# A change to a kernel

A Trainium2 kernel in raw Bass. Each change is traced through the code before it is run; then its result is given, and at the end why.

## The inputs

From the reference program:

~~~python
D_MODEL = 1024
BATCH = 1
SEQ = 1024
DEPTH = 1
DEC_BATCH = 8
DEC_SEQ = 1
PAST_LEN = 2048
PAGE_SIZE = 128
HEAD_DIM = 64
N_Q_HEADS = 8
N_KV_HEADS = 2
GQA_GROUP = N_Q_HEADS // N_KV_HEADS
ATTN_WIDTH = N_Q_HEADS * HEAD_DIM
KV_WIDTH = N_KV_HEADS * HEAD_DIM
WINDOW = 128
ROT_DIM = HEAD_DIM // 4
ROPE_THETA = 500000.0
N_REC_HEADS = 4
REC_DK = 128
REC_DV = 128
REC_WIDTH = N_REC_HEADS * REC_DK
REC_VWIDTH = N_REC_HEADS * REC_DV
REC_CHUNK = 64
MIX_WIDTH = ATTN_WIDTH + REC_VWIDTH
IN_SIZES = (ATTN_WIDTH, KV_WIDTH, KV_WIDTH, REC_WIDTH, REC_WIDTH, REC_VWIDTH, REC_VWIDTH)
IN_WIDTH = sum(IN_SIZES)
SPLIT_POINTS = tuple(int(s) for s in np.cumsum(IN_SIZES)[:-1])
D_FF = -(-8 * D_MODEL // (3 * 256)) * 256
EPS = 1e-6
kernel_name = 'hymba_swa_sink_hgrn2_decode_step'
F32 = jnp.float32
_drawn_inputs = setup_inputs
def setup_inputs(seed: int = 0) -> dict:
    key = jax.random.key(seed)
    ks = jax.random.split(key, 20)
    w_keep = min(WINDOW, PAST_LEN)
    nrm = jax.random.normal
    return {
        'x_prompt': nrm(ks[0], (BATCH, SEQ, D_MODEL), F32),
        'x_sample': nrm(ks[1], (DEC_BATCH, DEC_SEQ, D_MODEL), F32),
        'cache_k_win': nrm(ks[2], (DEPTH, DEC_BATCH, w_keep, N_KV_HEADS, HEAD_DIM), F32),
        'cache_v_win': nrm(ks[3], (DEPTH, DEC_BATCH, w_keep, N_KV_HEADS, HEAD_DIM), F32),
        'state_hgrn': 0.5 * nrm(ks[4], (DEPTH, DEC_BATCH, N_REC_HEADS, REC_DK, REC_DV), F32),
        'w_in': nrm(ks[5], (DEPTH, D_MODEL, IN_WIDTH), F32) * D_MODEL ** -0.5,
        'w_out': nrm(ks[6], (DEPTH, MIX_WIDTH, D_MODEL), F32) * MIX_WIDTH ** -0.5,
        'w_gate': nrm(ks[7], (DEPTH, D_MODEL, D_FF), F32) * D_MODEL ** -0.5,
        'w_up': nrm(ks[8], (DEPTH, D_MODEL, D_FF), F32) * D_MODEL ** -0.5,
        'w_down': nrm(ks[9], (DEPTH, D_FF, D_MODEL), F32) * D_FF ** -0.5,
        'norm_pre_mix': 1.0 + 0.02 * nrm(ks[10], (DEPTH, D_MODEL), F32),
        'norm_post_mix': 1.0 + 0.02 * nrm(ks[11], (DEPTH, D_MODEL), F32),
        'norm_pre_ffn': 1.0 + 0.02 * nrm(ks[12], (DEPTH, D_MODEL), F32),
        'norm_post_ffn': 1.0 + 0.02 * nrm(ks[13], (DEPTH, D_MODEL), F32),
        'attn_sinks': nrm(ks[14], (DEPTH, N_Q_HEADS), F32),
        'rec_lb': 0.5 * nrm(ks[15], (DEPTH + 1, REC_WIDTH), F32),
        'rec_out_norm': 1.0 + 0.02 * nrm(ks[16], (DEPTH, N_REC_HEADS, REC_DV), F32),
    }
def setup_inputs(seed=0):
    import zlib
    import numpy as np
    out = dict(_drawn_inputs(seed))
    spreads = {}
    factors = {'norm_post_mix': 3.39,
     'norm_pre_ffn': 3.478,
     'norm_post_ffn': 4.751,
     'attn_sinks': 3.609,
     'rec_out_norm': 3.352}
    for name, (base, spread) in spreads.items():
        noise = np.random.default_rng([zlib.crc32(name.encode()), seed]).standard_normal(out[name].shape)
        drawn = base * np.exp(spread * noise) if base else spread * noise
        out[name] = __import__('jax').numpy.asarray(drawn.astype(out[name].dtype))
    for name, factor in factors.items():
        out[name] = (out[name] * factor).astype(out[name].dtype)
    return out
~~~

## The kernel

This version passes the check below. Parts that the changes do not touch are left out, as marked.

~~~python
import math
import numpy as np
import concourse.bass as bass
from concourse import mybir
F32 = mybir.dt.float32
F32R = mybir.dt.float32r
U8 = mybir.dt.uint8
ALU = mybir.AluOpType
ACT = mybir.ActivationFunctionType
AX = mybir.AxisListType
P = 128
DM = 1024
SEQ, DECB = 1024, 8
ROWS = SEQ + DECB
KT = DM // P
HD, NQ, NKV = 64, 8, 2
GRP = NQ // NKV
WIN = 128
NREC, RD = 4, 128
DFF = 2816
FT = DFF // P
CH = 3
CW = ROWS // CH
NBLK = SEQ // P
RT = NBLK + 1
LEVELS = 7
PAST = 2048
ROT = HD // 4
THETA = 500000.0
EPS = 1e-6
SCALE = HD ** -0.5
NEG = -1.0e30
CQ, CK, CV = 0, NQ * HD, NQ * HD + NKV * HD
CRQ = CV + NKV * HD
CRF, CRI, CRG = CRQ + NREC * RD, CRQ + 2 * NREC * RD, CRQ + 3 * NREC * RD
TILES = [("k", 0), ("v", 0)] + [("q", t) for t in range(4)]
for _h in range(NREC):
    TILES += [("rq", _h), ("ri", _h), ("rf", _h)]
TILES += [("rg", h) for h in range(NREC)]
NIN = len(TILES)
NOUT = DM // P
N12 = NIN + NOUT
LEAD = 4
ORDER = [(n, c) for c in range(CH) for n in range(LEAD)] + [(n, c) for n in range(LEAD, NIN) for c in range(CH)]
UNITS = NIN * CH
LAST_UNIT = [max(u for u, (m, _) in enumerate(ORDER) if m == n) for n in range(NIN)]
NORM_ROWS = {0: (0, 1, 2), 1: (3,), 2: (4,), 3: (5,), 4: (6,), 5: (7,), 6: (8,)}
TICKS = 2 * UNITS
AT0 = 16
NITEM = 4 * NBLK
HG0, HGS = 55, 18
SA0 = 88
SR0, SRS = 99, 6
SLOTS = 24 + 12
ROW_OUT = (9, 11, 17, 19, 21, 24, 25, 27, 29)
ROW_IN = (12, 14, 20, 22, 24, 27, 28, 30, 32)
DOWN_SLOTS = (33, 34)
CHUNKS = tuple((CW * c, CW) for c in range(CH))
LAST_CHUNKS = ((0, CW), (CW, CW), (2 * CW, 7 * P - 2 * CW), (7 * P, ROWS - 7 * P))
LAST_ROWS = [9, 11, 17, 19, 22, 25, 29]
X2_VECTOR = (5, 8)
Y_VECTOR = (6, 8)
GROUPS = FT // 2
def rows_of(i):
    return (P * i, P if i < NBLK else DECB)
def shape_constants():
    ident = np.eye(P, dtype=np.float32)
    perm = np.zeros((P, P), np.float32)
    half = ROT // 2
    for b in range(0, P, HD):
        for d in range(half):
            perm[b + d + half, b + d] = -1.0
            perm[b + d, b + d + half] = 1.0
    q = WIN + np.arange(WIN)[:, None]
    k = np.arange(2 * WIN)[None, :]
    band = (k <= q) & (q - k < WIN)
    amask = np.where(band, 0.0, NEG).astype(np.float32)
    s, t = np.arange(P)[:, None], np.arange(P)[None, :]
    lmask = np.stack([(s // (2 * h) == t // (2 * h)) & (s // h % 2 == 0) & (t // h % 2 == 1)
                      for h in (2 ** n for n in range(LEVELS))], axis=1).astype(np.float32)
    pos = np.concatenate([np.arange(SEQ), np.full(DECB, PAST)]).astype(np.float32)
    inv = np.exp(-np.log(np.float32(THETA)) * np.arange(half, dtype=np.float32) * np.float32(2.0 / ROT))
    ang = (pos[None, :] * inv.astype(np.float32)[:, None]).astype(np.float32)
    cos, sin = np.ones((P, ROWS), np.float32), np.zeros((P, ROWS), np.float32)
    for b in range(0, P, HD):
        for d in range(ROT):
            cos[b + d], sin[b + d] = np.cos(ang[d % half]), np.sin(ang[d % half])
    return {"c_ident": ident, "c_perm": perm, "c_amask": amask, "c_lmask": lmask, "c_cos": cos, "c_sin": sin}
def build(nc, t_in, t_out):
    base = (nc.sbuf_base + 31) // 32 * 32
    end = nc.sbuf_top // 32 * 32
    def at(name, shape, dt, offset):
        size = math.prod(shape[1:]) * (1 if dt == U8 else 4)
        assert offset + size <= end, (name, offset + size - end)
        return nc.alloc_sbuf_tensor_at(name, shape, dt, offset=offset), (offset + size + 31) // 32 * 32
    o = base
    act_hi, o = at("act_hi", [P, KT, ROWS], F32R, o)
    act_lo, o = at("act_lo", [P, KT, ROWS], F32R, o)
    at_mix = o
    mix, o = at("mix", [P, KT, ROWS], F32, o)
    w_hi, o = at("w_hi", [P, 4, KT, P], F32R, o)
    w_lo, o = at("w_lo", [P, 4, KT, P], F32R, o)
    raw, o = at("raw", [P, 2, KT, P], F32, o)
    ident, o = at("ident", [P, P], F32, o)
    small_from = o
    def small(name, shape):
        nonlocal o
        x, o = at(name, shape, F32, o)
        return x
# ... lines 110 to 153 left out
    pt, o = at("pt", [P, 4, P], F32, o)
    orow, o = at("orow", [P, 2, HD], F32, o)
    amask, o = at("amask", [P, 2 * WIN], F32, o)
    lmask, o = at("lmask", [P, LEVELS, P], U8, o)
    at_hq = o
    hq, o = at("hq", [P, SEQ], F32, o)
    hk, o = at("hk", [P, SEQ], F32, o)
    hg, o = at("hg", [P, 1016], F32, o)
    ast, o = at("ast", [P, NBLK, P], F32, o)
    irow, o = at("irow", [P, NBLK, P], F32, o)
    at_krow = o
    krow, o = at("krow", [P, NBLK, P], F32, o)
    states, o = at("states", [P, NBLK + 1, P], F32, o)
    cos, oo = at("cos", [P, ROWS], F32, at_krow)
    sin, oo = at("sin", [P, ROWS], F32, oo)
    perm, _ = at("perm", [P, P], F32, at_krow - 2 * 4096 - 4064)
    kwin, _ = at("kwin", [P, P], F32, at_krow - 2 * 4096)
    lmask32, _ = at("lmask32", [P, LEVELS, P], F32, at_krow - 4096)
    kraw = r_f
    vt = r_i
    xr0, oo = at("xr0", [P, 2, DM], F32, at_mix + 4 * 4 * ROWS)
    hr0, oo = at("hr0", [P, 2, DM], F32, oo)
    assert oo <= at_mix + KT * 4 * ROWS
    xr0b, _ = at("xr0b", [P, DM], F32, at_prob)
    hr0b, _ = at("hr0b", [P, DM], F32, at_krow - 2 * 4096)
    def xr_first(i):
        w = rows_of(i)[1]
        return xr0b[0:w, :] if i % 3 == 2 else xr0[0:w, i % 3, :]
    def hr_first(i):
        w = rows_of(i)[1]
        return hr0b[0:w, :] if i % 3 == 2 else hr0[0:w, i % 3, :]
    gb0, _ = at("gb0", [P, DM], F32, at_hq)
# ... lines 186 to 191 left out
    ib, _ = at("ib", [DECB, DECB, P], F32, region + 8256)
# ... lines 193 to 211 left out
    x2b, _ = at("x2b", [P, RT, DM], F32, base)
# ... lines 213 to 216 left out
    def w_tiles(n):
        if NIN + 2 <= n < NIN + 6:
            return wx_hi[n - NIN - 2][:], wx_lo[n - NIN - 2][:]
        return w_hi[:, n % 4], w_lo[:, n % 4]
    x2d = nc.dram_tensor("x2_scratch", (ROWS, DM), F32).ap()
    pair = [nc.alloc_psum_tensor(f"pair{i}", [P, 2, 512], F32) for i in range(4)]
    bank = [pair[i // 2][:, i % 2, :] for i in range(8)]
    J = [bank[0], bank[1]]
    BS, BP, BO, BR = bank[2], bank[3], bank[4], bank[5]
    BL = [bank[6], bank[7]]
    NB = [bank[2], bank[3], bank[6], bank[7]]
    sems = {}
    def sem(name):
        if name not in sems:
            sems[name] = nc.alloc_semaphore(name)
        return sems[name]
# ... lines 233 to 238 left out
    def x_rows(i):
        return xp[P * i:P * i + P, :] if i < NBLK else xs
    def y_rows(i):
        return yp[P * i:P * i + P, :] if i < NBLK else ys
    def gain(name):
        return t_in[name].partition_broadcast(P).rearrange("p o d -> p (o d)")
    def cols(c):
        return slice(CW * c, CW * c + CW)
    def bc(ap, shape):
        return ap.broadcast_to(shape)
    def g_level(n):
        off = sum(SEQ >> m for m in range(1, n))
        return hg[:, off:off + (SEQ >> n)]
    def weight_parts(n):
        dst = raw[:, n % 2]
# ... lines 254 to 270 left out
    for n in range(N12, N12 + 4):
        raw_count.append(slot_total[n % 2] + 16 * ((n - N12) // 2 + 1))
    def unit_of(u):
        n, c = ORDER[u]
        return TILES[n] + (c,)
    def units_before(kinds, u):
        return sum(unit_of(v)[0] in kinds for v in range(min(u, UNITS)))
    def unit_index(kind, m, c):
        return ORDER.index((TILES.index((kind, m)), c))
    def split_at(tick):
        out = [n for n, t in ((4, 19), (5, 21), (NIN, 118), (NIN + 1, 121), (NIN + 2, 124), (NIN + 3, 126), (NIN + 4, 128),
                              (NIN + 5, 130)) if t == tick]
        if tick % 6 == 1 and 6 <= tick // 6 + 2 < NIN:
            out.append(tick // 6 + 2)
        return sorted(out)
    def row_steps(slot):
        return ([("in", i) for i in range(RT) if ROW_IN[i] == slot] + [("mid", i) for i in range(RT) if ROW_OUT[i] + 1 == slot]
                + [("out", i) for i in range(RT) if ROW_OUT[i] == slot])
    def slot_tiles(slot):
        return [NIN + 6 + k for k, v in enumerate((1, 3, 19, 20, 23, 24)) if v == slot]
    def chunk_of_rows(c):
        return -(-CW * (c + 1) // P)
    SILU = ("rq", "rg", "rf")
    ROPE = ("k", "q")
    WIN_LOADS = 2 * (1 + DECB) * 16
    NCONST = 5 * 16 + DECB * 16 + 16
    def attention_steps(tick):
        d = tick - AT0
        out = []
        if d % 2 == 0:
            for step, i in (("PT", d // 2 - 1), ("OT", d // 2 - 2), ("S", d // 2)):
                if 0 <= i < NITEM:
                    out.append((step, i))
        elif 0 <= (d - 3) // 2 < NITEM:
            out.append(("PV", (d - 3) // 2))
        return out
    def recurrence_steps(tick):
        out = []
        for h in range(NREC):
            d = tick - (HG0 + HGS * h)
            if d in (-4, -1):
                out.append(("it" + "ab"[d == -1], h))
            if d == -1:
                out.append(("prep", h))
            if d == 0:
                out.append(("diag", h))
            if 1 <= d <= LEVELS:
                out.append(("level", h, d - 1))
            out += [(s, h) for s, v in (("kta", 9), ("ktb", 10), ("u", 11), ("o", 13), ("ot", 16)) if d == v]
        return out
    def br_uses():
        out = []
        for tick in range(TICKS):
            out += rot_steps(tick)
            out += [("br", s) for s in recurrence_steps(tick) if s[0] in ("ita", "itb", "kta", "ktb")]
        return out
    ROPE_UNITS = [u for u in range(UNITS) if unit_of(u)[0] in ROPE]
    def rot_steps(tick):
        out = []
        if tick % 2 == 1 and (tick - 3) // 2 in ROPE_UNITS and tick >= 3:
            out.append(("rot", ROPE_UNITS.index((tick - 3) // 2)))
        out += [("vt", n) for n, t in enumerate((12, 22, 24)) if t == tick]
        if tick == 26:
            out.append(("kw", 0))
        return out
    def sample_steps(tick):
        out = []
        d = tick - SA0
        out += [(s,) for s, v in (("ks_t", 0), ("s_score", 2), ("s_turn", 4), ("s_back", 6), ("s_out", 7)) if d == v]
        for h in range(NREC):
            d = tick - (SR0 + SRS * h)
            out += [(s, h) for s, v in (("r_turn", 0), ("r_outer", 2), ("r_o", 4)) if d == v]
        d = tick - (SR0 + SRS * NREC)
        out += [(s,) for s, v in (("r_rows", 0), ("r_cols", 2)) if d == v]
        return out
    def y_added(i):
        by_vector = i in Y_VECTOR
        return sem("y_vector" if by_vector else "y_pool"), sum((k in Y_VECTOR) == by_vector for k in range(i + 1))
    def x2_back(i):
        return (sem("x2_back0"), 16) if i < 4 else (sem("x2_back1"), 32)
    def add_x(eng, i):
        w = rows_of(i)[1]
        eng.wait_ge(sem("p_t"), i + 1)
        eng.wait_ge(sem(f"x_in{i % 2}"), 16 * (i // 2 + 1))
        if i >= 2:
            eng.wait_ge(sem(f"x2_out{i % 2}"), 16 * (i // 2))
            eng.wait_ge(sem("h2_rows"), i - 1)
        eng.tensor_tensor(x2r[0:w, i % 2, :], tr[0:w, i % 2, :], xr[0:w, i % 2, :], ALU.add).then_inc(sem("x2"), 1)
    V_GROUPS = [(0, 4), (4, 4), (8, 1)]
# ... lines 360 to 362 left out
    def _(sp):
        def load_x(i):
            if i >= 3:
                sp.wait_ge(sem("h_rows"), i - 2)
            sp.dma_start(xr_first(i), x_rows(i)).then_inc(sem(f"x0_in{i % 3}"), 16)
        def load_weight(n):
            if n >= 2:
                sp.wait_ge(sem("w_split"), n - 1)
            for dst, src in weight_parts(n):
                sp.dma_start(dst, src).then_inc(sem(f"raw_in{n % 2}"), 16)
        load_x(0)
        sp.dma_start(gb0[:], gain("norm_pre_mix")).then_inc(sem("g_in"), 16)
        sp.dma_start(ident[:], t_in["c_ident"]).then_inc(sem("id_in"), 16)
        load_x(1)
        load_x(2)
        load_weight(0)
        load_x(3)
        load_weight(1)
        load_x(4)
        for dst, src in ((perm[:], t_in["c_perm"]), (cos[:], t_in["c_cos"]), (sin[:], t_in["c_sin"])):
            sp.dma_start(dst, src).then_inc(sem("rot_in"), 16)
        load_weight(2)
        load_x(5)
        load_weight(3)
        for dst, src in ((amask[:], t_in["c_amask"]), (lmask32[:], t_in["c_lmask"]),
                         (sink[:], t_in["attn_sinks"].partition_broadcast(P).rearrange("p o h -> p (o h)"))):
            sp.dma_start(dst, src).then_inc(sem("const_in"), 16)
        for l in range(2):
            sp.dma_start(lbl[:, l, :], t_in["rec_lb"][l].rearrange("(h p) -> p h", p=P), allow_slow_non_contiguous=True).then_inc(sem("const_in"), 16)
        sp.dma_start(rnorm[:], t_in["rec_out_norm"][0].rearrange("h v -> v h"), allow_slow_non_contiguous=True).then_inc(sem("const_in"), 16)
        for b in range(DECB):
            sp.dma_start(sinkc[NQ * b:NQ * b + NQ, :], t_in["attn_sinks"].rearrange("o h -> h o"), allow_slow_non_contiguous=True).then_inc(sem("const_in"), 16)
        for i in range(6, RT):
            load_x(i)
        stores = 0
        for tick in range(TICKS):
# ... lines 399 to 406 left out
            if tick == AT0 + 2 * NITEM + 5:
                sp.wait_ge(sem("at_out"), NITEM)
                sp.wait_ge(sem("kw_out"), 1)
                for dst, cache, new in ((ks, "cache_k_win", kn_s), (vs, "cache_v_win", vrow[:, NBLK, :])):
                    sp.dma_start(dst[0:P - 1, :, :], t_in[cache][0, :, 1:WIN].rearrange("b w n d -> w b (n d)"))\
                      .then_inc(sem("win_in"), 16)
                    for b in range(DECB):
                        sp.dma_start(dst[P - 1:P, b, :], new[b:b + 1, :]).then_inc(sem("win_in"), 16)
            if tick == SA0:
                sp.wait_ge(sem("win_in"), WIN_LOADS)
                for src, dst in ((ks, "k_s"), (vs, "v_s")):
                    sp.dma_start(t_out[dst][0].rearrange("b w n d -> w b (n d)"), src[:]).then_inc(sem("stored"), 16)
            for step in sample_steps(tick + 1):
                if step[0] == "r_turn":
# ... lines 421 to 424 left out
                    else:
                        sp.wait_ge(sem("at_out"), NITEM)
                    sp.dma_start(st[:], t_in["state_hgrn"][0, :, h].rearrange("b k v -> k b v")).then_inc(sem("st_in"), 16)
            for step in sample_steps(tick):
                if step[0] == "r_o":
# ... lines 430 to 444 left out
        def ffn_raw(g, j, k):
            w = t_in["w_gate" if k == 0 else "w_up"][0]
            n = N12 + 4 * g + 2 * j + k
            sp.wait_ge(sem("w_split"), n - 1)
            sp.dma_start(raw[:, k], w[:, bass.ds(2 * P * g + P * j, P)].rearrange("(k p) n -> p k n", p=P))\
              .then_inc(sem(f"raw_in{k}"), 16)
        def load_row(i, buf, src, free_sem, free_val):
            if free_val > 0:
                sp.wait_ge(sem(free_sem), free_val)
            r, w = rows_of(i)
            sp.dma_start(buf[0:w, i % 2, :], src).then_inc(sem(f"x_in{i % 2}"), 16)
        def ffn_down(g):
            for j in range(2):
                if not isinstance(g, int) or g > 0:
                    sp.wait_ge(sem("d_split"), 2 * g + j - 1)
                sp.dma_start(draw[:, j, :], t_in["w_down"][0, bass.ds(2 * P * g + P * j, P), :]).then_inc(sem(f"draw_in{j}"), 16)
        load_row(0, xr, x_rows(0), "", 0)
        load_row(1, xr, x_rows(1), "", 0)
# ... lines 463 to 478 left out
        def next_raw(g):
            for j in range(2):
                for k in range(2):
                    ffn_raw(g + 1, j, k)
# ... lines 483 to 498 left out
    def _(pool):
        def weight_lo(n, slot=None):
            hi, lo = w_tiles(n) if slot is None else (w_hi[:, slot], w_lo[:, slot])
            pool.wait_ge(sem("w_hi_done"), n + 1)
            pool.tensor_tensor(lo, raw[:, (n if slot is None else slot) % 2], hi.bitcast(F32), ALU.subtract)\
                .then_inc(sem("w_split"), 1)
# ... lines 505 to 508 left out
        pool.wait_ge(sem("const_in"), NCONST)
        pool.tensor_copy(lmask[:], lmask32[:]).then_inc(sem("lmask_done"), 1)
        for tick in range(TICKS):
            for step in recurrence_steps(tick):
# ... lines 513 to 525 left out
        def hidden_lo(q, j, c, e):
            pool.wait_ge(sem("h_hi_done"), q + 1)
            pool.tensor_tensor(h_lo[:, j, cols(c)], hf[:, e, :], h_hi[:, j, cols(c)].bitcast(F32), ALU.subtract)\
                .then_inc(sem("h_lo_done"), 1)
        def down_lo_tile(g, j):
            pool.wait_ge(sem("d_hi_done"), 2 * g + j + 1)
            pool.tensor_tensor(d_lo[:, j, :], draw[:, j, :], d_hi[:, j, :].bitcast(F32), ALU.subtract)\
                .then_inc(sem("d_split"), 1)
# ... lines 534 to 544 left out
        def down_lo(g):
            for j in range(2):
                down_lo_tile(g, j)
        def next_lo(g, j):
            for k in range(2):
                weight_lo(4 * g + (N12 + 4 + 2 * j + k), (N12 + 2 * j + k) % 4)
        def ffn(g, more):
            down_lo(g)
            for j in range(2):
                for c in range(CH):
                    hidden_lo(6 * g + (3 * j + c), j, c, (3 * j + c) % 2)
                if more:
                    next_lo(g, j)
# ... lines 558 to 569 left out
    def _(act):
        def copy(out, in_):
            return act.activation(out, in_, ACT.Copy)
# ... lines 573 to 590 left out
        def root(out, in_, scale, done, value):
            act.wait_ge(sem(done), value)
            return act.activation(out, in_, ACT.Sqrt, bias=eps[0:out.shape[0], :], scale=scale)
        def squares(i):
            r, w = rows_of(i)
            act.wait_ge(sem(f"x0_in{i % 3}"), 16 * (i // 3 + 1))
            if i >= 3:
                act.wait_ge(sem("n_tr"), 2 * (i - 2))
            act.activation(hr_first(i), xr_first(i), ACT.Square, accum_out=ss[0:w, 0, i:i + 1]).then_inc(sem("n_ss"), 1)
            root(std[0:w, 0, i:i + 1], ss[0:w, 0, i:i + 1], 1.0 / DM, "n_ss", i + 1).then_inc(sem("n_std"), 1)
        def high(i, tr_sem, hi_sem, banks):
            r, w = rows_of(i)
            for kk in range(2):
                q = 2 * i + kk
                act.wait_ge(sem(tr_sem), q + 1)
                copy(act_hi[:, 4 * kk:4 * kk + 4, r:r + w],
                     banks[q % len(banks)].rearrange("p (k r) -> p k r", k=4)[:, :, 0:w]).then_inc(sem(hi_sem), 1)
# ... lines 608 to 616 left out
                copy(kraw[:, cols(c)], src).then_inc(sem("unit_act"), 1)
            elif kind == "v":
                copy(vt[:, cols(c)], src).then_inc(sem("unit_act"), 1)
            elif kind == "q":
                copy(mix[:, m, cols(c)], src).then_inc(sem("unit_act"), 1)
# ... lines 622 to 627 left out
                copy(r_i[:, cols(c)], src).then_inc(sem("unit_act"), 1)
# ... lines 629 to 632 left out
                act.activation(th[:, s % 2, :], src, ACT.Tanh, scale=0.5).then_inc(sem("unit_act"), 1)
        def mix_high(c):
            act.wait_ge(sem("at_out"), NITEM)
            act.wait_ge(sem("s_mixed"), 1)
            copy(act_hi[:, 0:4, cols(c)], mix[:, 0:4, cols(c)]).then_inc(sem("mix_hi"), 1)
            act.wait_ge(sem("th_read"), units_before(SILU, UNITS - CH + c + 1))
            if c == CH - 1:
                act.wait_ge(sem("mix_done"), 1)
            copy(act_hi[:, 4:8, cols(c)], mix[:, 4:8, cols(c)]).then_inc(sem("mix_hi"), 1)
        for tick in range(TICKS):
# ... lines 643 to 690 left out
            for step in recurrence_steps(tick):
# ... lines 692 to 702 left out
                if step[0] == "o":
                    act.wait_ge(sem("o_mm"), h + 1)
                    for c in range(NBLK):
                        ins = act.activation(ast[:, c, :], BL[c // 4][:, P * (c % 4):P * (c % 4) + P], ACT.Square,
                                             accum_out=oss[:, c:c + 1])
                    ins.then_inc(sem("o_ss"), 1)
                    root(ostd[:], oss[:], 1.0 / (4 * RD), "o_ss", h + 1).then_inc(sem("o_std"), 1)
            for step in sample_steps(tick):
# ... lines 711 to 739 left out
        def gate(q, e, first=False):
            act.wait_ge(sem("gate_mm"), q + 1)
            if not first:
                act.wait_ge(sem("hf_done"), q - 1)
            act.activation(sg[:, e, :], bank[e][:, 0:CW], ACT.Silu).then_inc(sem("gate_done"), 1)
        def hidden_hi(q, j, c, e):
            act.wait_ge(sem("hf_done"), q + 1)
            copy(h_hi[:, j, cols(c)], hf[:, e, :]).then_inc(sem("h_hi_done"), 1)
        for slot in range(SLOTS):
            for step, i in row_steps(slot):
# ... lines 750 to 764 left out
            if slot < 24:
# ... lines 766 to 768 left out
                act.wait_ge(sem("mix_lo"), 2 * c + 2)
                copy(mix[:, m, cols(c)], J[u % 2][:, 0:CW]).then_inc(sem("unit_act"), 1)
            for n in slot_tiles(slot):
                weight_hi(n)
# ... lines 773 to 785 left out
        def down_hi(g):
            for j in range(2):
                act.wait_ge(sem(f"draw_in{j}"), 16 * g + 16)
                act.wait_ge(sem("down_mm"), 24 * g)
                copy(d_hi[:, j, :], draw[:, j, :]).then_inc(sem("d_hi_done"), 1)
        def next_hi(g, j, done):
            for k in range(2):
                n = 4 * g + (N12 + 4 + 2 * j + k)
                weight_hi(n, (N12 + 2 * j + k) % 4, slot_total[k] + 16 * (2 + j + 1) + 32 * g, (("gate_mm", "up_mm")[k], done))
        def ffn(g, more):
            down_hi(g)
            for j in range(2):
                for c in range(CH):
                    q, e = 6 * g + (3 * j + c), (3 * j + c) % 2
                    gate(q, e)
                    hidden_hi(q, j, c, e)
                if more:
                    next_hi(g, j, 6 * g + (3 * j + 3))
# ... lines 804 to 817 left out
    def _(pe):
        def rows_to_cols(rows, i, banks, q_sem, free_sem):
            r, w = rows_of(i)
            for kk in range(2):
                q = 2 * i + kk
                if q >= len(banks):
                    pe.wait_ge(sem(free_sem), q - len(banks) + 1)
                for k in range(4):
                    mm = pe.transpose(banks[q % len(banks)][:, P * k:P * k + w],
                                      rows[:, P * (4 * kk + k):P * (4 * kk + k) + P], ident[0:w, 0:w])
                mm.then_inc(sem(q_sem), 1)
        pe.wait_ge(sem("id_in"), 16)
        def products(out, weights, c, lo, hi):
            for k in range(lo, hi):
                for s, (a, b) in enumerate(((weights[0], act_hi), (weights[0], act_lo), (weights[1], act_hi))):
                    mm = pe.matmul(out, a[:, k, :], b[:, k, cols(c)], start=(k == 0 and s == 0), stop=(k == KT - 1 and s == 2))
            return mm
        def keep_warm(n):
            for _ in range(n):
                pe.transpose(BR[:, 0:P], ident[:], ident[:])
        br_free = None
        def take_br(sem_name, value):
            nonlocal br_free
            if br_free is not None:
                pe.wait_ge(sem(br_free[0]), br_free[1])
            br_free = (sem_name, value)
        bl_free = None
        def take_bl(sem_name, value):
            nonlocal bl_free
            if bl_free is not None:
                pe.wait_ge(sem(bl_free[0]), bl_free[1])
            bl_free = (sem_name, value)
        for tick in range(TICKS):
            u, half = tick // 2, tick % 2
            n, c = ORDER[u]
            if half == 0:
# ... lines 854 to 856 left out
                    pe.wait_ge(sem("h_rows"), i + 1)
                    rows_to_cols(hr_first(i), i, NB, "n_tr", "n_lo")
                if u == 0:
                    keep_warm(12)
                if u < LEAD * CH:
                    pe.wait_ge(sem("n_lo"), 2 * min(RT, chunk_of_rows(c)))
                pe.wait_ge(sem("w_split"), n + 1)
                if u >= 2:
                    pe.wait_ge(sem("unit_act"), u - 1)
                    if unit_of(u - 2)[0] in ("rq", "rg"):
                        pe.wait_ge(sem("th_read"), units_before(SILU, u - 1))
            mm = products(J[u % 2][:, 0:CW], w_tiles(n), c, 4 * half, 4 * half + 4)
            if half:
                mm.then_inc(sem("unit"), 1)
            for step in rot_steps(tick):
                if step[0] == "rot":
                    r = step[1]
                    if r == 0:
                        pe.wait_ge(sem("rot_in"), 48)
                    v = ROPE_UNITS[r]
                    kind, m, c = unit_of(v)
                    pe.wait_ge(sem("unit_act"), v + 1)
                    src = kraw[:, cols(c)] if kind == "k" else mix[:, m, cols(c)]
                    take_br("rot_read", r + 1)
                    pe.matmul(BR[:, 0:CW], perm[:], src, start=True, stop=True).then_inc(sem("rot_mm"), 1)
                if step[0] == "vt":
                    b0, nb = V_GROUPS[step[1]]
                    pe.wait_ge(sem("unit_act"), unit_index("v", 0, 1 if step[1] == 0 else 2) + 1)
                    take_br("v_rows", step[1] + 1)
                    for b in range(nb):
                        r, w = rows_of(b0 + b)
                        mm = pe.transpose(BR[0:w, P * b:P * b + P], vt[:, r:r + w], ident[:])
                    mm.then_inc(sem("v_turned"), 1)
                if step[0] == "kw":
                    pe.wait_ge(sem("rope"), ROPE_UNITS.index(unit_index("k", 0, 2)) + 1)
                    take_br("kw_out", 1)
                    for (r, w), c in ((rows_of(NBLK - 1), 0), (rows_of(NBLK), P)):
                        for g in range(NKV):
                            mm = pe.matmul(BR[0:w, c:c + P], kt2[:, g, r:r + w], ident[:], start=(g == 0), stop=(g == NKV - 1))
                    mm.then_inc(sem("kw_mm"), 1)
            for step, i in attention_steps(tick):
                t, j, e = i // NBLK, i % NBLK, i % 2
                kbs = (1,) if j == 0 else (0, 1)
                if step == "S":
                    c = (P * (j + 1) - 1) // CW
                    pe.wait_ge(sem("rope"), 1 + max(ROPE_UNITS.index(unit_index(*x, c)) for x in (("k", 0), ("q", t))))
                    if i == 0:
                        pe.wait_ge(sem("n_lo"), 2 * RT)
# ... lines 905 to 907 left out
                    if j == 0:
                        pe.matmul(out[:, :, WIN:], mix[:, t, 0:P], kt2[:, :, 0:P], start=True, stop=True).then_inc(sem("at_s"), 1)
                    else:
                        pe.matmul(out, mix[:, t, P * j:P * j + P], kt2[:, :, P * (j - 1):P * (j + 1)],
                                  start=True, stop=True).then_inc(sem("at_s"), 1)
                elif step == "PT":
                    pe.wait_ge(sem("at_exp"), i + 1)
# ... lines 915 to 930 left out
                elif step == "OT":
                    pe.wait_ge(sem("at_or"), i + 1)
                    pe.transpose(BO[:, P:2 * P], orow[:].rearrange("p g d -> p (g d)"), ident[:]).then_inc(sem("at_ot"), 1)
            for step in recurrence_steps(tick):
                h = step[1]
                if step[0] in ("ita", "itb"):
                    a = step[0] == "itb"
                    if not a:
                        pe.wait_ge(sem("unit_act"), unit_index("ri", h, 2) + 1)
                    take_br("i_rows", 2 * h + a + 1)
                    for b in range(4):
# ... lines 942 to 995 left out
            for step in sample_steps(tick):
# ... lines 997 to 1009 left out
                if step[0] == "s_turn":
                    pe.wait_ge(sem("s_scored"), 1)
                    pe.transpose(BP[0:DECB * NQ, 0:P], stx[:], ident[:]).then_inc(sem("s_turn"), 1)
                if step[0] == "s_back":
                    pe.wait_ge(sem("s_prob"), 1)
                    pe.transpose(BP[:, 0:DECB * NQ], px[:], ident[0:DECB * NQ, 0:DECB * NQ]).then_inc(sem("s_back"), 1)
                if step[0] == "s_out":
                    pe.wait_ge(sem("s_pt"), 1)
# ... lines 1018 to 1042 left out
                if step[0] == "r_rows":
                    pe.wait_ge(sem("s_os"), NREC)
                    pe.transpose(BP[0:NREC * DECB, 0:P], o_s[:].rearrange("p h b -> p (h b)"), ident[:]).then_inc(sem("so_turned"), 1)
                if step[0] == "r_cols":
                    n = NREC * DECB
                    pe.wait_ge(sem("so_norm"), 1)
                    pe.transpose(BP[:, 0:n], px[0:n, :], ident[0:n, 0:n]).then_inc(sem("so_cols"), 1)
        def cols_to_rows(i, out, out_sem):
            r, w = rows_of(i)
            for m in range(KT):
                mm = pe.transpose(out[0:w, m // 4, P * (m % 4):P * (m % 4) + P], mix[:, m, r:r + w], ident[:])
            mm.then_inc(sem(out_sem), 1)
        for slot in range(SLOTS):
            for step, i in row_steps(slot):
                if step == "out":
                    pe.wait_ge(sem("unit_act"), UNITS + NOUT * min(CH, (P * i + rows_of(i)[1] - 1) // CW + 1))
                    if i:
                        pe.wait_ge(sem("p_t"), i)
# ... lines 1061 to 1064 left out
            if slot < 24:
                m, c = slot % NOUT, slot // NOUT
                n, u = NIN + m, UNITS + slot
                if c == 0:
                    pe.wait_ge(sem("w_split"), n + 1)
                pe.wait_ge(sem("unit_act"), u - 1)
                if slot < 2:
                    pe.wait_ge(sem("th_read"), units_before(SILU, UNITS - 1 + slot))
                if m == 0:
                    pe.wait_ge(sem("mix_lo"), 2 * c + 2)
                products(J[u % 2][:, 0:CW], w_tiles(n), c, 0, KT).then_inc(sem("unit"), 1)
            else:
                q, k = (slot - 24) // 2, slot % 2
# ... lines 1078 to 1082 left out
                if q < 2 and k == 0:
                    pe.wait_ge(sem("unit_act"), UNITS + 24)
                if q >= 2:
                    pe.wait_ge(sem(("gate_done", "hf_done")[k]), q - 1)
                s4 = (N12 + 2 * j + k) % 4
                products(bank[2 * k + q % 2][:, 0:CW], (w_hi[:, s4], w_lo[:, s4]), c, 0, KT).then_inc(sem(("gate_mm", "up_mm")[k]), 1)
        def up(g):
            for j in range(2):
                for c in range(CH):
                    q = 6 * g + 3 * j + c
                    e = (3 * j + c) % 2
                    for k in range(2):
                        if c == 0:
                            pe.wait_ge(sem("w_split"), 4 * g + (N12 + 2 * j + k + 1))
                        pe.wait_ge(sem(("gate_done", "hf_done")[k]), q - 1)
                        s4 = (N12 + 2 * j + k) % 4
                        products(bank[2 * k + e][:, 0:CW], (w_hi[:, s4], w_lo[:, s4]), c, 0, KT)\
                            .then_inc(sem(("gate_mm", "up_mm")[k]), 1)
# ... lines 1101 to 1115 left out
        def last_rows(i):
            r, w = rows_of(i)
            pe.wait_ge(sem("acc_done"), 24 * (GROUPS - 1) + KT * (1 + max(c for c, (c0, _) in enumerate(LAST_CHUNKS) if c0 < r + w)))
            if i >= 2:
                pe.wait_ge(sem("y_t"), i - 1)
            cols_to_rows(i, pair[i % 2], "y_tr")
# ... lines 1122 to 1130 left out
    def _(dve):
        chain = [0]
        def then(ins):
            chain[0] += 1
            ins.then_inc(sem("dve_chain"), 1)
            dve.wait_ge(sem("dve_chain"), chain[0])
        dve.memset(eps[:], EPS).then_inc(sem("eps_set"), 1)
        def norm_rows(i):
            r, w = rows_of(i)
            dve.wait_ge(sem("n_std"), i + 1)
            then(dve.reciprocal(rstd[0:w, 0, i:i + 1], std[0:w, 0, i:i + 1]))
            if i == 0:
                dve.wait_ge(sem("g_in"), 16)
            dve.scalar_tensor_tensor(out=hr_first(i), in0=xr_first(i), scalar=rstd[0:w, 0, i:i + 1],
                                     in1=gb0[0:w, :], op0=ALU.mult, op1=ALU.mult).then_inc(sem("h_rows"), 1)
        def low(i, hi_sem, lo_sem, banks):
            r, w = rows_of(i)
            for kk in range(2):
                q = 2 * i + kk
                dve.wait_ge(sem(hi_sem), q + 1)
                dve.tensor_tensor(act_lo[:, 4 * kk:4 * kk + 4, r:r + w],
                                  banks[q % len(banks)].rearrange("p (k r) -> p k r", k=4)[:, :, 0:w],
                                  act_hi[:, 4 * kk:4 * kk + 4, r:r + w].bitcast(F32), ALU.subtract).then_inc(sem(lo_sem), 1)
        norm_rows(0)
        norm_rows(1)
        def lower_bound():
            dve.wait_ge(sem("const_in"), NCONST)
            then(dve.tensor_tensor(lbt[:, 4, :], lbl[:, 0, :], lbl[:, 1, :], ALU.max))
            dve.tensor_tensor(lbt[:, 0, :], lbl[:, 0, :], lbt[:, 4, :], ALU.subtract)
            dve.tensor_tensor(lbt[:, 1, :], lbl[:, 1, :], lbt[:, 4, :], ALU.subtract).then_inc(sem("lb_in"), 1)
            then(dve.tensor_scalar(nsink[:], sink[:], -1.0, None, ALU.mult))
            dve.wait_ge(sem("lb_exp"), 1)
            then(dve.tensor_tensor(lbt[:, 5, :], lbt[:, 2, :], lbt[:, 3, :], ALU.add))
            then(dve.reciprocal(lbt[:, 6, :], lbt[:, 5, :]))
            then(dve.tensor_tensor(lbt[:, 4, :], lbt[:, 2, :], lbt[:, 6, :], ALU.mult))
            then(dve.tensor_scalar(lbt[:, 5, :], lbt[:, 4, :], -0.5, 0.5, ALU.mult, ALU.add))
            then(dve.tensor_tensor(lbt[:, 6, :], lbt[:, 4, :], lbt[:, 5, :], ALU.add))
        f_scale, f_shift = lbt[:, 5, :], lbt[:, 6, :]
        def rope(r):
            kind, m, c = unit_of(ROPE_UNITS[r])
            if r == 0:
                dve.wait_ge(sem("rot_in"), 48)
            dve.wait_ge(sem("rot_mm"), r + 1)
            x = kraw[:, cols(c)] if kind == "k" else mix[:, m, cols(c)]
            tmp = sm_rope[:, 0:CW]
            then(dve.tensor_tensor(x, x, cos[:, cols(c)], ALU.mult))
            ins = dve.tensor_tensor(tmp, BR[:, 0:CW], sin[:, cols(c)], ALU.mult)
            ins.then_inc(sem("rot_read"), 1)
            dve.wait_ge(sem("rot_read"), r + 1)
            if kind == "q":
                dve.tensor_tensor(x, x, tmp, ALU.add).then_inc(sem("rope"), 1)
            else:
                if c == 0:
                    dve.wait_ge(sem("kt2_zero"), 1)
                dve.tensor_tensor(kt2[0:HD, 0, cols(c)], kraw[0:HD, cols(c)], tmp[0:HD, :], ALU.add)
                dve.tensor_tensor(kt2[HD:P, 1, cols(c)], kraw[HD:P, cols(c)], tmp[HD:P, :], ALU.add).then_inc(sem("rope"), 1)
        sm_rope = hk
        def unit_read(u):
            kind, m, c = unit_of(u)
            src = J[u % 2][:, 0:CW]
            if kind == "ri":
                if c == CH - 1:
                    dve.wait_ge(sem("unit_act"), u + 1)
                    dve.tensor_copy(i_s[:, m, :], r_i[:, SEQ:ROWS]).then_inc(sem("s_saved"), 1)
            if kind not in SILU:
                return
            s = units_before(SILU, u)
            dve.wait_ge(sem("unit_act"), u + 1)
            if kind == "rf":
                if m and c == 0:
# ... lines 1201 to 1215 left out
            else:
# ... lines 1217 to 1222 left out
                if c == CH - 1:
                    then(dve.tensor_copy(g_s[:, m, :], th[:, s % 2, w:CW]))
                dve.tensor_tensor(dst, dst, th[:, s % 2, 0:w], ALU.mult).then_inc(sem("th_read"), 1)
        def decay(h, n):
            hs = 1 << n
            g = r_f[:, 0:SEQ] if n == 0 else g_level(n)
            gv = g.rearrange("p (b e) -> p b e", e=2)
            qv = hq[:].rearrange("p (b e s) -> p b e s", e=2, s=hs)
            kv = hk[:].rearrange("p (b e s) -> p b e s", e=2, s=hs)
            nb = SEQ // (2 * hs)
            if n:
                dve.wait_ge(sem("g_prod"), LEVELS * h + n)
            dve.tensor_tensor(qv[:, :, 1, :], qv[:, :, 1, :], bc(gv[:, :, 0].unsqueeze(2), [P, nb, hs]), ALU.mult)
            dve.tensor_tensor(kv[:, :, 0, :], kv[:, :, 0, :], bc(gv[:, :, 1].unsqueeze(2), [P, nb, hs]), ALU.mult)\
                .then_inc(sem("hq_step"), 1)
        def mix_low(c):
            for kk in range(2):
                dve.wait_ge(sem("mix_hi"), 2 * c + kk + 1)
                dve.tensor_tensor(act_lo[:, 4 * kk:4 * kk + 4, cols(c)], mix[:, 4 * kk:4 * kk + 4, cols(c)],
                                  act_hi[:, 4 * kk:4 * kk + 4, cols(c)].bitcast(F32), ALU.subtract).then_inc(sem("mix_lo"), 1)
        for tick in range(TICKS):
            for i in NORM_ROWS.get(tick // 2, ()) if tick % 2 == 0 else ():
# ... lines 1245 to 1255 left out
            for step, i in attention_steps(tick):
# ... lines 1257 to 1273 left out
                elif step == "PV":
# ... lines 1275 to 1277 left out
                    dve.tensor_tensor(orow[:], BO[:, 0:P].rearrange("p (g d) -> p g d", g=2),
                                      bc(rden[:, e, :].unsqueeze(2), [P, 2, HD]), ALU.mult).then_inc(sem("at_or"), 1)
            for step in recurrence_steps(tick):
                h = step[1]
# ... lines 1282 to 1287 left out
                if step[0] == "diag":
# ... lines 1289 to 1293 left out
                    for a in range(2):
                        ins = dve.tensor_tensor(ast[:, 4 * a:4 * a + 4, :], BL[a].rearrange("p (b t) -> p b t", b=4),
                                                bc(ident[:].unsqueeze(1), [P, 4, P]), ALU.mult)
                    ins.then_inc(sem("diag_read"), 1)
                    dve.wait_ge(sem("diag_read"), h + 1)
                if step[0] == "level":
# ... lines 1300 to 1311 left out
                if step[0] == "u":
# ... lines 1313 to 1317 left out
                    for c in range(NBLK):
# ... lines 1319 to 1321 left out
                        else:
                            ins = dve.scalar_tensor_tensor(out=states[:, c + 1, :], in0=states[:, c, :], scalar=gl[:, c:c + 1],
                                                           in1=u_c, op0=ALU.mult, op1=ALU.add)
                        ins.then_inc(sem("chain"), 1)
                        dve.wait_ge(sem("chain"), NBLK * h + c + 1)
                if step[0] == "o":
# ... lines 1328 to 1330 left out
                    for a in range(2):
                        ins = dve.tensor_tensor(orn[:, 4 * P * a:4 * P * a + 4 * P].rearrange("p (b t) -> p b t", b=4),
                                                BL[a].rearrange("p (b t) -> p b t", b=4),
                                                bc(orstd[:, 4 * a:4 * a + 4].unsqueeze(2), [P, 4, P]), ALU.mult)
                    ins.then_inc(sem("o_norm"), 1)
                if step[0] == "ot":
                    for a in range(2):
# ... lines 1338 to 1401 left out
        def hidden(q, e, first=False):
            dve.wait_ge(sem("up_mm"), q + 1)
            dve.wait_ge(sem("gate_done"), q + 1)
            if not first:
                dve.wait_ge(sem("h_lo_done"), q - 1)
            dve.tensor_tensor(hf[:, e, :], bank[2 + e][:, 0:CW], sg[:, e, :], ALU.mult).then_inc(sem("hf_done"), 1)
# ... lines 1408 to 1443 left out
        def up(g):
            for j in range(2):
                for c in range(CH):
                    hidden(6 * g + (3 * j + c), (3 * j + c) % 2)
# ... lines 1448 to 1470 left out
_OUTS = [("y_prompt", (1, SEQ, DM)), ("y_sample", (DECB, 1, DM)), ("k_p", (1, 1, WIN, NKV, HD)), ("v_p", (1, 1, WIN, NKV, HD)),
         ("st_p", (1, 1, NREC, RD, RD)), ("k_s", (1, DECB, WIN, NKV, HD)), ("v_s", (1, DECB, WIN, NKV, HD)),
         ("st_s", (1, DECB, NREC, RD, RD))]
def kernel(**inputs):
    import concourse.bacc as bacc
    from concourse.bass_utils import run_bass_kernel_spmd
    nc = bacc.Bacc("TRN2", target_bir_lowering=False, num_devices=1)
    arrays = {name: np.ascontiguousarray(a) for name, a in inputs.items()}
    arrays.update(shape_constants())
    t_in = {name: nc.dram_tensor(f"{name}_dram", a.shape, mybir.dt.from_np(a.dtype), kind="ExternalInput").ap()
            for name, a in arrays.items()}
    t_out = {name: nc.dram_tensor(f"{name}_out", shape, F32, kind="ExternalOutput").ap() for name, shape in _OUTS}
    build(nc, t_in, t_out)
    r = run_bass_kernel_spmd(nc, [{f"{name}_dram": a for name, a in arrays.items()}], core_ids=[0])
    return tuple(r.results[0][f"{name}_out"] for name, _ in _OUTS)
~~~

## The check

Each version is built for the chip and then run in the instruction-level simulator with its race detector on. The run must end, and the outputs must be finite and agree with the reference within bounds. A version can fail by a data race, a semaphore race, a deadlock, NaN or inf, wrong values, a read of memory that it has not written, or a refusal by the build. The simulator fills memory that was never written with NaN and refuses most reads of bytes that still belong to an earlier tile.

## Change 1, to the kernel above

~~~diff
--- before.py
+++ after.py
@@ -26,6 +26,7 @@
 LEVELS = 7
 PAST = 2048
 ROT = HD // 4
+ROT_MASK = list(range(ROT // 2, ROT)) + list(range(ROT // 2)) + list(range(ROT, 32))
 THETA = 500000.0
 EPS = 1e-6
 SCALE = HD ** -0.5
@@ -59,18 +60,13 @@
 LAST_CHUNKS = ((0, CW), (CW, CW), (2 * CW, 7 * P - 2 * CW), (7 * P, ROWS - 7 * P))
 LAST_ROWS = [9, 11, 17, 19, 22, 25, 29]
 X2_VECTOR = (5, 8)
-Y_VECTOR = (6, 8)
+Y_VECTOR = (8,)
 GROUPS = FT // 2
 def rows_of(i):
     return (P * i, P if i < NBLK else DECB)
 def shape_constants():
     ident = np.eye(P, dtype=np.float32)
-    perm = np.zeros((P, P), np.float32)
     half = ROT // 2
-    for b in range(0, P, HD):
-        for d in range(half):
-            perm[b + d + half, b + d] = -1.0
-            perm[b + d, b + d + half] = 1.0
     q = WIN + np.arange(WIN)[:, None]
     k = np.arange(2 * WIN)[None, :]
     band = (k <= q) & (q - k < WIN)
@@ -84,8 +80,8 @@
     cos, sin = np.ones((P, ROWS), np.float32), np.zeros((P, ROWS), np.float32)
     for b in range(0, P, HD):
         for d in range(ROT):
-            cos[b + d], sin[b + d] = np.cos(ang[d % half]), np.sin(ang[d % half])
-    return {"c_ident": ident, "c_perm": perm, "c_amask": amask, "c_lmask": lmask, "c_cos": cos, "c_sin": sin}
+            cos[b + d], sin[b + d] = np.cos(ang[d % half]), np.sin(ang[d % half]) * (-1 if d < half else 1)
+    return {"c_ident": ident, "c_amask": amask, "c_lmask": lmask, "c_cos": cos, "c_sin": sin}
 def build(nc, t_in, t_out):
     base = (nc.sbuf_base + 31) // 32 * 32
     end = nc.sbuf_top // 32 * 32
@@ -166,7 +162,6 @@
     states, o = at("states", [P, NBLK + 1, P], F32, o)
     cos, oo = at("cos", [P, ROWS], F32, at_krow)
     sin, oo = at("sin", [P, ROWS], F32, oo)
-    perm, _ = at("perm", [P, P], F32, at_krow - 2 * 4096 - 4064)
     kwin, _ = at("kwin", [P, P], F32, at_krow - 2 * 4096)
     lmask32, _ = at("lmask32", [P, LEVELS, P], F32, at_krow - 4096)
     kraw = r_f
@@ -379,7 +374,7 @@
         load_x(3)
         load_weight(1)
         load_x(4)
-        for dst, src in ((perm[:], t_in["c_perm"]), (cos[:], t_in["c_cos"]), (sin[:], t_in["c_sin"])):
+        for dst, src in ((cos[:], t_in["c_cos"]), (sin[:], t_in["c_sin"])):
             sp.dma_start(dst, src).then_inc(sem("rot_in"), 16)
         load_weight(2)
         load_x(5)
@@ -869,16 +864,6 @@
             if half:
                 mm.then_inc(sem("unit"), 1)
             for step in rot_steps(tick):
-                if step[0] == "rot":
-                    r = step[1]
-                    if r == 0:
-                        pe.wait_ge(sem("rot_in"), 48)
-                    v = ROPE_UNITS[r]
-                    kind, m, c = unit_of(v)
-                    pe.wait_ge(sem("unit_act"), v + 1)
-                    src = kraw[:, cols(c)] if kind == "k" else mix[:, m, cols(c)]
-                    take_br("rot_read", r + 1)
-                    pe.matmul(BR[:, 0:CW], perm[:], src, start=True, stop=True).then_inc(sem("rot_mm"), 1)
                 if step[0] == "vt":
                     b0, nb = V_GROUPS[step[1]]
                     pe.wait_ge(sem("unit_act"), unit_index("v", 0, 1 if step[1] == 0 else 2) + 1)
@@ -1169,14 +1154,13 @@
         def rope(r):
             kind, m, c = unit_of(ROPE_UNITS[r])
             if r == 0:
-                dve.wait_ge(sem("rot_in"), 48)
-            dve.wait_ge(sem("rot_mm"), r + 1)
+                dve.wait_ge(sem("rot_in"), 32)
+            dve.wait_ge(sem("unit_act"), ROPE_UNITS[r] + 1)
             x = kraw[:, cols(c)] if kind == "k" else mix[:, m, cols(c)]
             tmp = sm_rope[:, 0:CW]
-            then(dve.tensor_tensor(x, x, cos[:, cols(c)], ALU.mult))
-            ins = dve.tensor_tensor(tmp, BR[:, 0:CW], sin[:, cols(c)], ALU.mult)
-            ins.then_inc(sem("rot_read"), 1)
-            dve.wait_ge(sem("rot_read"), r + 1)
+            then(dve.stream_shuffle(tmp, x, ROT_MASK))
+            dve.tensor_tensor(x, x, cos[:, cols(c)], ALU.mult)
+            then(dve.tensor_tensor(tmp, tmp, sin[:, cols(c)], ALU.mult))
             if kind == "q":
                 dve.tensor_tensor(x, x, tmp, ALU.add).then_inc(sem("rope"), 1)
             else:
~~~

### Trace

1. The hunks in order:
- `ROT_MASK` is a new Python list built from `ROT` = 16.
- `Y_VECTOR` goes from `(6, 8)` to `(8,)`, which touches `y_added` and the sems `y_vector` and `y_pool`.
- `perm` leaves the constants, and `sin` takes a sign of -1 where `d < half`.
- The SBUF name `perm`, its load and one `rot_in` increment go.
- The PE "rot" branch goes: its waits on `rot_in`, `unit_act` and the BR owner, the matmul into BR, and `rot_mm`.
- `rope` now waits on `rot_in` 32 and `unit_act`, shuffles `x` into `tmp` (the first 344 columns of `hk`), and no longer increments `rot_read`.

2. Mask shape. `range(8,16)` gives 8 entries, `range(8)` gives 8 and `range(16,32)` gives 16, so the total is 32. Entry 0 is 8, entry 7 is 15, entry 8 is 0, entry 15 is 7, and 16 to 31 map to themselves. The permutation is its own inverse, so reading it as source-of-output or as destination-of-input gives the same result.

3. Is a 32-entry shuffle enough for 128 partitions? The old matrix moved data only between `b + d` and `b + d + 8`, with b = 0 or 64, inside partitions 0-15 and 64-79. Neither pair crosses a 32-partition quadrant. The Trainium skill (VectorE: DVE Perf Modes) describes the reshape block's SHUFFLE as a 32-way permute. If it is applied per quadrant, partitions 32-47 and 96-111 are swapped too. There `sin` stays at its `np.zeros` value, because d runs only to 15 from b. The product is finite times 0, and the add leaves `x*cos` with cos = 1.

4. Sign. Old: `perm[b+d+half, b+d] = -1.0`, so column b+d of the matmul is -x[b+d+8], times sin. New: x[b+d+8] times -sin for d < 8. Old upper half: `perm[b+d, b+d+half] = 1.0` gives +x[b+d] times sin. New: d from 8 to 15 has factor 1 and the shuffle supplies x[d-8]. `ang[d % half]` is unchanged. Precedence applies the factor to the sine alone. The values agree for k, q and the eight sample columns, which share the table.

5. Load count. `rot_in` now receives two DMAs of 16, and DVE waits for 32, the full total. No partial count can satisfy it. PE's wait for 48 is deleted with its block, so no printed wait asks for 48.

6. Producer of `x`. The old path reached ACT's copy through PE: `unit_act` v+1, then `rot_mm`. The new line is `dve.wait_ge(sem("unit_act"), ROPE_UNITS[r] + 1)`. `ROPE_UNITS` is 0, 2, 3, 4, 6, 7, 8, 10, 11, 12 to 17. For r = 0 the wait is 1, for r = 4 it is 7, and for r = 14 it is 18. ACT's printed copies for k, v and q increment once per unit in unit order, so the count covers this unit's write.

7. Inside one rope. The shuffle writes `tmp` and reads `x`; `then` waits for its completion. Only then does the cos product overwrite `x`, and the sine product reads finished `tmp`. The cos product has no increment of its own. Is its result visible to the final add? The sine product follows it on the same engine and is waited on. The skill calls the VectorE queue strict FIFO and says the next op starts only after the pipe drains, so the later completion covers the earlier. For q and k, both operands are complete at the add.

8. Between ropes: can the next shuffle overwrite `tmp` while the previous add reads it? Previously the cos product's `then` stood between; now only the `unit_act` wait does. The access is write after read on one in-order engine. The skill's warning about missing waits concerns read after write; for this direction it describes the next op not starting until the pipe empties. At tick 7 to tick 9, tick 8 also runs `norm_rows(5)`, whose reciprocal is waited on through `then`. Ticks 31 to 37 have attention work between ropes, but its DVE waits are partly omitted. The FIFO and drain close the hazard; the detector's treatment of it is not printed.

9. BR bank. The PE owner chain lacks the rot entries. First taker: `vt` at tick 12, with `br_free` None. Before it only `keep_warm` wrote BR, on PE itself, and nobody reads that. At tick 22 PE waits `v_rows` 1, at 24 `v_rows` 2, at 26 `v_rows` 3, then the `ita` step at tick 51 waits `kw_out` 1. Each reader is still waited on before rewriting, and `rot_read` is no longer passed to `take_br`.

10. Leftover names. Printed code has no wait on `rot_mm` or `rot_read`. `br_uses` still lists rot steps, but no printed caller exists. Omitted lines might wait on either; that is undecidable here and not assumed.

11. Lost indirect ordering. The old `rot_mm` also told DVE that PE had read `x` and `perm`. PE no longer reads either there. `perm` lay at the start of `hg`, since 8192 + 4064 bytes below `at_krow` is exactly `hg`'s base, so removing it takes away a hazard. Attention still waits on `rope`, and `kw` waits for its k unit through `rope`, so PE sees rotated data. `tmp` in `hk` keeps its place and its writer engine; no new owner is introduced.

12. Operand legality. Shuffle input and output are both fp32, SBUF, 128 partitions by 344, starting at partition 0. The sine product moves from one PSUM plus one SBUF input to two SBUF inputs, both starting in quadrant 0, so the different-quadrant hang does not apply. The skill lists STREAM_SHUFFLE as a VectorE op at 1x. The builder method's exact signature is not printed.

13. Deadlock question in the tick order. Rope r runs on the old schedule, tick 2u+3, if the omitted DVE caller is unchanged. It now needs ACT's unit u without PE's matmul, a subset of its former prerequisites. No new backward wait arises.

14. `Y_VECTOR`. Row 6: formerly `y_vector` 1, now `y_pool` 7 (rows 0 to 6). Row 7: `y_pool` 7 becomes 8. Row 8: `y_vector` 2 becomes 1. `y_added` derives all of these from the tuple. The issuing loops are in omitted lines; if they test membership as the helper does, increments and waits move together. Rows 0 to 5 already use the pool path.

15. Weighing. Signs, mask, load count, producer wait and BR ownership all hold. The riskiest new access is the shuffle reading `x` straight after ACT wrote it, closed by `dve.wait_ge(sem("unit_act"), ROPE_UNITS[r] + 1)`, with its result closed by `then`. Residual risk is the `tmp` reuse across ropes and the unseen users of `Y_VECTOR`, `rot_mm` and `rot_read`. The forecast is a pass.

Verdict before the run: it passes the check (chance of passing: 82 in 100).

### Result

The version failed with a data race.

~~~text
RaceCondition: Single-core race (core 0)
WRITE(hk_99) without proper synchronization with prior op READ(hk_99) which is DVE instruction #52, but this WRITE is only synchronized with DVE instructions through #51.
Prior Instruction I-7626 : DVE TensorTensor wait:S[dve_chain]>=17 out=[dt.float32@kt2_86_set+344:[[2064, 64], [1, 344]]] in=[dt.float32@r_f_90_set+344:[[1032, 64], [1, 344]], dt.float32@hk_99_set:[[1024, 64], [1, 344]]] op=AluOpType.add 
Current Instruction I-7633 : DVE StreamShuffle wait:S[unit_act]>=7 out=[dt.float32@hk_99_set:[[1024, 128], [1, 344]]] in=[dt.float32@mix_51_set+344:[[8256, 128], [1, 344]]] mask=(8, 9, 10, 11, 12, 13, 14, 15, 0, 1, 2, 3, 4, 5, 6, 7, 16, 17, 18, 19, 20, 21, 22, 23, 24, 25, 26, 27, 28, 29, 30, 31)  update:S[dve_chain]++1
~~~

## Trying a fix

The message sets the StreamShuffle that waits `unit_act` 7 against an earlier read of `hk`. `ROPE_UNITS[4]` is 6, so the write is rope 4's shuffle, with `mix` columns from 344 as input. The read is the first `kt2` add of rope 3, the k unit of chunk 1. That rope ends with `rope` reaching 4, for which DVE never waits. Formerly the cos product's `then` completed between that add and the next write of `tmp`. The change makes the shuffle the first write, before any DVE completion wait, so DVE is synchronized only through #51 and the add is #52. Step 8 raised this reuse but let queue order close it. Rope r must wait for `rope` r; placed in the function, this covers every pair of ropes.

~~~diff
--- before.py
+++ after.py
@@ -1156,4 +1156,6 @@
             if r == 0:
                 dve.wait_ge(sem("rot_in"), 32)
+            if r:
+                dve.wait_ge(sem("rope"), r)
             dve.wait_ge(sem("unit_act"), ROPE_UNITS[r] + 1)
             x = kraw[:, cols(c)] if kind == "k" else mix[:, m, cols(c)]
~~~

Each rope increments `rope` once, on its last add, so count r means all ropes before r have finished, the first k add included by DVE order. The wait refers only to earlier DVE work, so it adds no cycle, and no memory is added. What remains is a fault hidden behind this one: left-out users of `rot_mm` or `rot_read`, or the left-out loops that follow `Y_VECTOR`. A pass is the likelier result. Chance of passing: 82 in 100.

The patched version passed the check.

The pass confirms that waiting for the earlier ropes' `rope` count closes the reported race and that no second fault remained for the check; the patched version was not run on a chip. It cures the fault and keeps the whole change. It gives up only issuing a shuffle before the previous rope's last add completes. The try's "for which DVE never waits" holds for printed lines alone, since DVE code is left out.

## Why change 1 failed

The deciding rule comes from the run: the detector requires a completed wait or an explicit drain even for a write after a read on DVE. In the passing kernel, the waited `then(dve.tensor_tensor(x, x, cos[:, cols(c)], ALU.mult))` supplied it before `tmp` was written.

For the reported pair the VectorE page's held model predicts no harm: the second k add starts in quadrant 2, so the next quadrant-0 instruction is held. Two q ropes in a row use operands that all start in quadrant 0, so by that model the second is not held by the operands of the first.

The trace in hindsight. Step 8 asked the right question and closed it wrongly: "The FIFO and drain close the hazard; the detector's treatment of it is not printed." Issue order was taken as completion, although the VectorE page says that an op that is not held starts earlier. The code itself waits through `then` between dependent DVE ops.

Step 8 also tested only the stretch from tick 7 to 9, where a norm's waited reciprocal may intervene. Its "tick 8 also runs `norm_rows(5)`" is not supported: `NORM_ROWS` lists row 6 for tick 8, and the DVE lines that use it are left out. `NORM_ROWS` has nine rows, so that cover runs out. Chain value 17 equals nine norm reciprocals plus two waits in each of four ropes, so likely every norm's reciprocal was behind DVE before the last adds of rope 3.

Step 7 leaned on the same drain statement; its ordering holds because the sine product's completion is waited on. Step 15 listed `tmp` reuse as residual risk, yet ranked the input read first.

To carry over. When DVE instructions that reuse a scratch buffer are reordered or lose a wait, find the completed wait or explicit drain between the previous trip's last reader and the new first writer, on every trip. On DVE, queue order alone does not satisfy this race detector.
